# A change to a kernel

A Trainium2 kernel in raw Bass. Each change is traced through the code before it is run; then its result is given, and at the end why.

## The inputs

From the reference program:

~~~python
D_MODEL = 1024
BATCH = 1
SEQ = 256
DEPTH = 1
ATTN_HEADS = 8
ATTN_KV_HEADS = 2
ATTN_GROUP = ATTN_HEADS // ATTN_KV_HEADS
ATTN_HEAD_DIM = 64
ATTN_WIDTH = ATTN_HEADS * ATTN_HEAD_DIM
KV_WIDTH = ATTN_KV_HEADS * ATTN_HEAD_DIM
WINDOW = 128
ATTN_BLOCK = 128
HGRN_HEADS = 4
HGRN_DK = 128
HGRN_DV = 128
HGRN_WIDTH = HGRN_HEADS * HGRN_DK
HGRN_V_WIDTH = HGRN_HEADS * HGRN_DV
HGRN_CHUNK = 32
N_BRANCHES = 2
IN_WIDTH = ATTN_WIDTH + 2 * KV_WIDTH + 2 * HGRN_WIDTH + 2 * HGRN_V_WIDTH + N_BRANCHES * D_MODEL
PEER_HEADS = 8
PEER_N_KEYS = 128
PEER_N_EXPERTS = PEER_N_KEYS * PEER_N_KEYS
PEER_KEY_DIM = 128
PEER_TOPK = 16
PEER_TOKEN_BLOCK = 128
EPS = 1e-6
MASK_VALUE = -1e30
N_MEM = 256
D_MIX = D_MODEL
D_A = D_MIX // 4
D_B = D_MIX // 4
D_C = D_MIX // 2
H_A = 4
H_B = 4
H_C = 4
DH_A = D_A // H_A
DH_B = D_B // H_B
DH_C = D_C // H_C
CHUNK = 128
CONV_B = 31
CONV_C = 4
CONV_F = 3
N_XHEADS = 4
DH_X = D_MODEL // N_XHEADS
D_FF = ((8 * D_MODEL // 3 + 255) // 256) * 256
def setup_inputs(seed=0):
    out = dict(first_inputs(seed))
    for name, value in second_inputs(seed + 1).items():
        if name != "x":
            out[name + "_2"] = value
    return out
def setup_inputs(seed=0):
    import zlib
    import numpy as np
    out = dict(_drawn_inputs(seed))
    spreads = {}
    factors = {'hgrn_lb_logits': 3.351,
     'norm_mix_g_2': 2.989,
     'b_igate_2': 64.0,
     'ln_a_g_2': 8.0,
     'ln_a_b_2': 8.0,
     'conv_b_b_2': 4.061,
     'gn_b_g_2': 8.0,
     'gn_b_b_2': 8.0,
     'conv_c_b_2': 3.574,
     'hn_c_g_2': 7.824,
     'skip_c_2': 8.0,
     'norm_x_g_2': 8.0,
     'norm_mem_g_2': 8.0,
     'norm_ffn_g_2': 11.962,
     'conv_f_b_2': 17.227,
     'final_g_2': 7.844}
    for name, (base, spread) in spreads.items():
        noise = np.random.default_rng([zlib.crc32(name.encode()), seed]).standard_normal(out[name].shape)
        drawn = base * np.exp(spread * noise) if base else spread * noise
        out[name] = __import__('jax').numpy.asarray(drawn.astype(out[name].dtype))
    for name, factor in factors.items():
        out[name] = (out[name] * factor).astype(out[name].dtype)
    return out
~~~

## The kernel

This version passes the check below. Parts that the changes do not touch are left out, as marked.

~~~python
from contextlib import ExitStack
import numpy as np
import concourse.bass as bass
from concourse import mybir
ALU = mybir.AluOpType
ACT = mybir.ActivationFunctionType
# ... lines 7 to 12 stand in the diff
P = 128
D = 1024
T = 256
TB = 2
KD = D // P
DFF = 2816
EPS = 1e-6
LN_EPS = 1e-5
NEG = -1e30
UNIT = 1024
NRAW = 4
# ... lines 24 to 29 stand in the diff
    ("w_in_g", 16),
    ("w_ap", 4),
    ("w_hp", 4),
    ("w_out", 8),
    ("w_pq", 16),
    ("u", 128),
    ("v", 128),
# ... lines 37 to 54 left out
CON1 = [("hmask", 128), ("mean128", 128), ("reset", 1024), ("lb", 8), ("g_hgrn", 1), ("sinks", 8)]
CON0 = [("dist", 256), ("wmask", 256)]
CON2 = [
    ("mean64", 128), ("mean128", 128), ("ones", 128), ("causal", 128), ("sel", 512), ("lng", 256), ("lnb", 256),
# ... lines 59 to 75 left out
def pair_table():
    stages = [
        ("w_in_t", 0, 18, 2, "ev_act"), ("w_in_g", 0, 16, 2, "ev_act"), ("w_ap", 0, 4, 1, "ev_dve"),
        ("w_hp", 0, 4, 1, "ev_dve"), ("w_pq", 0, 16, 2, "ev_act"), ("u", 0, 128, 2, "ev_act"),
        ("w_xk", 0, 6, 2, "ev_act"), ("w2_t", 0, 8, 2, "ev_act"), ("w2_o", 0, 4, 2, "ev_act"),
        ("w2_v", 0, 2, 2, "ev_act"), ("w2_u", 0, 2, 2, "ev_act"), ("w_xk2", 0, 2, 2, "ev_act"),
        ("w_xq", 0, 8, 2, "ev_act"), ("w_up", 0, 44, 2, "ev_dve"),
    ]
    last, freed, first, n = [], [], {}, {"ev_act": 0, "ev_dve": 0}
# ... lines 85 to 91 left out
PAIR_LAST, PAIR_FREED, PAIR = pair_table()
# ... lines 93 to 113 left out
hi lo_dve lo_pool w acc0 acc1 ev_act ev_dve
n_sq n_sum n_rstd n_scaled n_tr n_hi n_lo r_add final half
sig lb_dve lb_act at_bias at_pe at_act at_dve hi_ev hg_pe hg_act hg_dve mg_sum mg_hi mg_lo
sc_pe sc_act rt_pe rt_act rt_dve g_og g_pe g_mul ca_hi ca_lo
# ... lines 118 to 128 left out
class Side:
    def __init__(self):
        self.lists, self.marks = [[], [], [], []], set()
    def step(self, n=1):
        for _ in range(n):
            for z in self.lists:
                went = False
                while z and not went:
                    try:
                        next(z[0])
                        went = True
                    except StopIteration:
                        z.pop(0)
    def drain(self):
        while any(self.lists):
            self.step()
    def until(self, mark):
        while mark not in self.marks:
            self.step()
def build(nc, x, mem, wdram, keep_d, con0_d, con1_d, con2_d, keys_d, w2c_d, gf_d, gf2_d, out):
    ctx = ExitStack()
    with ctx:
        def sb(name, n, dt=F32, c=ctx):
            return c.enter_context(nc.sbuf_tensor(name, [P, n], dt))
        def sem(name):
            return ctx.enter_context(nc.semaphore(name))
        banks = [ctx.enter_context(nc.psum_tensor(f"bank{i}", [P, 512], F32)) for i in range(8)]
        raw = [sb(f"raw{i}", UNIT) for i in range(NRAW)]
        whi = [sb(f"whi{i}", UNIT, F32R) for i in range(NSPL)]
        wlo = [sb(f"wlo{i}", UNIT, F32R) for i in range(NSPL)]
        keep = sb("keep", NKEEP)
        xres = sb("xres", 2048)
        hTh = sb("hTh", 2048, F32R)
        hTl = sb("hTl", 2048, F32R)
        small = sb("small", 256)
        with ExitStack() as c:
# ... lines 165 to 177 stand in the diff
            R1 = (sb("R1h", 4096, F32R, c), sb("R1l", 4096, F32R, c))
        with ExitStack() as c:
            A2 = sb("A2", 32768, c=c)
        with ExitStack() as c:
            R3 = (sb("R3h", 4096, F32R, c), sb("R3l", 4096, F32R, c))
            A3 = sb("A3", 24576, c=c)
        A4 = sb("A4", 8192)
        R4 = (sb("R4h", 5632, F32R), sb("R4l", 5632, F32R))
# ... lines 186 to 197 left out
        def t4(ap, a, b):
            return ap.rearrange("p (a b c) -> p a b c", a=a, b=b)
# ... lines 200 to 213 left out
        hTv = (t3(hTh[:, :], KD), t3(hTl[:, :], KD))
# ... lines 215 to 217 left out
        q_s = a1(1536, 1024)
# ... lines 219 to 229 left out
        h_b = a1(9728, 1024)
# ... lines 231 to 234 left out
        h_sq = a1(14848, 1024)
# ... lines 236 to 240 left out
        C1 = pick(A1, c1_at, OFF1)
# ... lines 242 to 249 left out
        yo = scr[:, 0:1024]
        kdT = h_kdn.rearrange("p (b h d) -> p b h d", b=2, h=4)
        AT = h_AT.rearrange("p (b h t) -> p b h t", b=2, h=4)
        hSv = h_S.rearrange("p (h n v) -> p h n v", h=4, n=8)
        hiv = hi_s.rearrange("p (b h v) -> p b h v", b=2, h=4)
# ... lines 255 to 305 left out
        rows = a3(14848, 2304)
        conv_o = A3[:, NCON2:NCON2 + 512]
        conv_p = A3[:, NCON2 + 512:NCON2 + 1024]
        ksc = t3(a3(17152, 512), 4)
        cn = t3(a3(17664, 516), 4)
        comb = t3(a3(18180, 516), 4)
# ... lines 312 to 319 stand in the diff
        hst = small[:, 84:132]
        hmv = t3(small[:, 132:148], 8)
        dn, hq, hs, hb = (small[:, o:o + 8] for o in (148, 156, 164, 208))
        stg = small[:, 176:208]
        def row_(i):
            return rows[0:4, i * T:i * T + T]
# ... lines 326 to 328 left out
        p2 = t4(a3(8192, 2048), 4, 2)
# ... lines 330 to 334 left out
        cF = A4[:, 1024:2048]
        gfin2 = A4[:, 6144:7168]
        aF = two((R4[0][:, :], R4[1][:, :]), 22)
        def gate_bank(half, g):
            return 4 * half + (g + 3 * half) % 4
        def W(i):
# ... lines 341 to 347 stand in the diff
                    e.wait_ge(*free[b])
                free[b] = None
            def mm(o, l, r, st=True, sp_=True):
                return e.matmul(o, l, r, start=st, stop=sp_, skip_group_check=True)
            def three(o, a, b, start, stop):
                mm(o, a[0], b[0], start, False)
                mm(o, a[0], b[1], False, False)
                return mm(o, a[1], b[0], False, stop)
            def tr(o, i):
                k = i.shape[0]
# ... lines 358 to 362 left out
            def norm_pe(j, src, bks=(0, 1, 2, 3)):
                for b in range(TB):
                    for k2 in range(4):
                        if b == 0:
                            use(bks[k2])
# ... lines 368 to 376 left out
            def lin_T(u0, units, src, K, first=None, after=None, steps=(1,)):
                per = KD // K
                for u in range(units):
                    i = u0 + u
                    wv = [z.rearrange("p (n k c) -> p n k c", n=per, k=K) for z in unit(i)]
                    for j in range(per):
                        n = u * per + j
                        q = pair[0]
                        bk = 4 + q % 3
                        if n % 2 == 0:
                            use(bk)
                        for k in range(K):
                            if n == 0 and first:
# ... lines 390 to 395 stand in the diff
                            pair[0] += 1
                    ins.then_inc(s["w"], 1)
                    if after:
                        after(u)
                    side.step(steps[(i + 1) % len(steps)])
            def lin_A(u0, src, K, N, bks, ready, pair=True):
                per, nh = UNIT // N, N // 512
                def block(u, b, wv, half=None):
                    for kk in range(per):
                        k = u * per + kk
                        for h in range(nh) if half is None else (half,):
                            if k == 0:
                                use(bks[b * nh + h])
                            ins = three(banks[bks[b * nh + h]][:, :], [z[:, k, b * P:(b + 1) * P] for z in src],
                                        [z[:, kk, h * 512:(h + 1) * 512] for z in wv], k == 0, k == K - 1)
                    return ins
                units = K // per
                for u in range(units - 2 if pair else units):
# ... lines 414 to 417 left out
                    side.step()
# ... lines 419 to 434 left out
                side.step()
            def attention(blk):
                nk, Sv, Ev, Bv, pTv = att_views(blk)
                a0, d0 = (0, 4)[blk], (0, 8)[blk]
                e.wait_ge(s["ev_act"], 3)
                for h2 in range(4):
                    use(h2)
                    pb = t3(banks[h2][:, :], 2)
                    for q in range(2):
                        h = 2 * h2 + q
                        kv, j = h // 4, h % 4
                        ins = mm(pb[:, q, 0:nk], aqT[64 * kv:64 * kv + 64, j, blk * P:(blk + 1) * P],
# ... lines 447 to 449 left out
                for _ in range(5):
                    yield
                for kv in range(2):
                    for a in range(blk + 1):
                        g = kv * (blk + 1) + a
                        e.wait_ge(s["at_dve"], d0 + 6 + kv)
                        use(g)
# ... lines 457 to 463 left out
                use(bo)
                po = banks[bo]
                for kv in range(2):
                    for j in range(4):
                        for a in range(blk + 1):
                            ins = mm(po[64 * kv:64 * kv + 64, j * P:(j + 1) * P],
                                     av[:, a * P + 64 * kv:a * P + 64 * kv + 64], pTv[kv][:, a, j, :], a == 0, a == blk)
# ... lines 471 to 476 stand in the diff
                e.wait_ge(s["hg_dve"], 9)
                for b in range(TB):
                    use(b)
                    for h in range(4):
                        ins = tr(banks[b][:, h * P:(h + 1) * P], h_kd[:, h * T + b * P:h * T + (b + 1) * P])
                    ins.then_inc(s["hg_pe"], 1)
                    free[b] = (s["hg_act"], 6 + b)
                for b in range(TB):
                    use(2 + b)
                    for h in range(4):
                        ins = mm(banks[2 + b][:, h * P:(h + 1) * P], h_kinv[:, h * T + b * P:h * T + (b + 1) * P],
# ... lines 488 to 525 stand in the diff
                    yield
                e.wait_ge(s["rt_dve"], 4 * b + 2)
                use(b)
                for q, z in enumerate([sel_i[0], sel_i[1], bex]):
                    ins = tr(banks[b][:, q * P:(q + 1) * P], z)
                ins.then_inc(s["rt_pe"], 1)
                free[b] = (s["rt_dve"], 4 * b + 3)
# ... lines 533 to 539 stand in the diff
                    yield
# ... lines 541 to 549 stand in the diff
            def mem_norm():
                for _ in range(4 + 2 + 2):
                    yield
                norm_pe(2, mscr, (4, 5, 6, 7))
                yield
                for _ in range(4):
                    yield
# ... lines 557 to 563 left out
            def gate_rows():
                e.wait_ge(s["wg_lo"], 1)
                use(0)
                for k in range(KD):
                    ins = three(banks[0][0:36, 0:256], [z[:, 36 * k:36 * k + 36] for z in wgp],
                                [z[:, k, :] for z in hTv], k == 0, k == KD - 1)
                ins.then_inc(s["gr_pe"], 1)
                free[0] = (s["gr_dve"], 1)
                for _ in range(7):
# ... lines 573 to 575 left out
                use(1)
# ... lines 577 to 582 left out
            def mixer_a():
# ... lines 584 to 587 left out
                use(7)
                for h in range(4):
                    for b in range(TB):
                        o = (h // 2) * 256 + b * P
                        ins = mm(banks[7][64 * (h % 2):64 * (h % 2) + 64, o:o + P],
# ... lines 593 to 598 left out
            def mixer_b():
                yield
                for _ in B_TAPS:
# ... lines 602 to 604 left out
                use(7)
                mm(banks[7][:, :], C2("mean64"), conv_o).then_inc(s["mb_pe"], 1)
# ... lines 607 to 610 left out
                mm(banks[7][:, :], C2("mean64"), conv_p).then_inc(s["mb_pe"], 1)
# ... lines 612 to 616 left out
            def mixer_c():
# ... lines 618 to 670 left out
                for h in range(4):
# ... lines 672 to 676 left out
                    mm(banks[h][:, 258:387], qTm[:, h, P:T], cn[:, h, :]).then_inc(s["hd_pe"], 1)
# ... lines 678 to 694 left out
            def cross():
                for h2 in range(2):
                    while pair[0] - PAIR["w_xq"] < 2 * (h2 + 1):
                        yield
                    for b in range(TB):
                        e.wait_ge(s["ev_act"], PAIR_FREED[PAIR["w_xq"] + 2 * h2 + 1][1])
                        use(b)
                        pb = t3(banks[b][:, :], 2)
                        for q in range(2):
                            for k in range(2):
                                ins = mm(pb[:, q, :], qT2[:, 2 * (2 * h2 + q) + k, b * P:(b + 1) * P],
# ... lines 706 to 709 left out
                    for b in range(TB):
                        e.wait_ge(s["cr_dve"], 6 * h2 + 2 * b + 2)
                        use(2 + b)
# ... lines 713 to 719 left out
                    for i in range(2):
                        h = 2 * h2 + i
                        e.wait_ge(s["cr_act"], 6 * h2 + 4)
                        use(i)
                        for j in range(2):
                            for a in range(2):
                                ins = mm(banks[i][:, j * 256:(j + 1) * 256],
# ... lines 727 to 734 left out
            lin_T(BASE["w_in_t"], 4, hTv, KD, normed(0))
            e.wait_ge(s_con1, 16)
            i = BASE["w_in_t"] + 4
            use(6)
            wv = [t3(z, KD) for z in unit(i)]
            for k in range(KD):
                ins = three(banks[6][:, 0:256], [z[:, k, :] for z in wv], [z[:, k, :] for z in hTv], k == 0, k == KD - 1)
            ins.then_inc(s["w"], 1)
            wv = [t3(z, KD) for z in unit(i + 1)]
            for b in range(TB):
                for k in range(KD):
                    ins = three(banks[6][:, 256 + b * P:256 + (b + 1) * P], [z[:, k, b * P:(b + 1) * P] for z in hTv],
                                [z[:, k, :] for z in wv], k == 0, k == KD - 1)
            ins.then_inc(s["w"], 1)
            free[6] = (s["ev_act"], 3)
            pair[0] += 1
            side.lists[0] += [attention(0), attention(1)]
            lin_T(BASE["w_in_t"] + 6, 8, hTv, KD)
            side.lists[1].append(hgrn())
            lin_T(BASE["w_in_t"] + 14, 4, hTv, KD)
            lin_A(BASE["w_in_hi"], hTv, KD, 512, (5, 6), lambda k: None, False)
            free[5], free[6] = (s["hi_ev"], 1), (s["hi_ev"], 2)
            lin_T(BASE["w_in_g"], 16, hTv, KD)
# ... lines 758 to 764 stand in the diff
                free[i] = (s["r_add"], i + 1)
            norm_pe(1, scr)
            lin_T(BASE["w_pq"], 16, hTv, KD, normed(1))
            e.wait_ge(s["ev_act"], PAIR_FREED[PAIR["w_pq"] + 7][1])
            e.wait_ge(s_keys, 16)
            for b in range(TB):
                for g in range(4):
                    use(g)
                    for q in range(4):
                        ins = mm(banks[g][:, q * P:(q + 1) * P], qT[:, 4 * g + q, b * P:(b + 1) * P],
# ... lines 775 to 778 left out
            lin_T(BASE["u"], 62, hTv, KD, steps=U1_STEPS)
            side.drain()
            side.lists[0] += [gates(0), gates(1)]
            lin_T(BASE["u"] + 62, 66, hTv, KD)
            for i in range(4):
                use(i)
            for n in range(128):
# ... lines 786 to 810 left out
                side.step()
                if n == 72:
                    side.lists[0].append(mem_norm())
            for i in range(4):
                free[i] = (s["r_add"], 4 + i + 1)
            side.lists[0].append(bridge())
            side.step()
            lin_T(BASE["w_xk"], 6, mT, KD, lambda k: e.wait_ge(s["n_lo"], 24) if k == 0 else None)
# ... lines 819 to 874 left out
        def act_program(e):
# ... lines 876 to 878 left out
            def act(o, i, func, **kw):
                return e.activation(o, i, func, **kw)
# ... lines 881 to 914 left out
            def lin_A(u0, units, per=1, ready=None, hold=False, pair=True):
                for u in range(units):
# ... lines 917 to 920 left out
                    if not pair or u != units - 2:
                        side.step()
# ... lines 923 to 953 left out
            def hgrn():
                for _ in range(5):
                    yield
                e.wait_ge(s["hg_dve"], 4)
                act(scr[:, 0:1024], f_s, ACT.Ln).then_inc(s["hg_act"], 1)
                for _ in range(4):
                    yield
                bl = h_b.rearrange("p (n c) -> p n c", c=32)[:, :, 31:32]
                e.wait_ge(s["hg_dve"], 5)
                act(eb, h_b, ACT.Exp).then_inc(s["hg_act"], 1)
                act(h_kinv, h_b, ACT.Exp, scale=-1.0).then_inc(s["hg_act"], 1)
                yield
                act(decay.unsqueeze(2), bl, ACT.Exp).then_inc(s["hg_act"], 1)
                e.wait_ge(s["hg_dve"], 6)
                act(h_kd, h_kd, ACT.Exp).then_inc(s["hg_act"], 1)
                yield
                yield
                for b in range(TB):
# ... lines 972 to 985 stand in the diff
                e.wait_ge(own.sem, own.n)
# ... lines 987 to 993 stand in the diff
                for _ in range(6):
                    yield
                for z in range(2):
# ... lines 997 to 1005 stand in the diff
                    act(z, z, ACT.Sigmoid).then_inc(s["sig"], 1)
                    yield
            def routing(b):
                for _ in range(21):
                    yield
                e.wait_ge(s["rt_dve"], 4 * b + 1)
                act(bex, bex, ACT.Exp).then_inc(s["rt_act"], 1)
                yield
                for _ in range(8):
                    yield
            def cut_acts(n):
                if n > 127:
                    return
                e.wait_ge(s["g_mul"], 32 if n < 64 else 64)
# ... lines 1020 to 1022 left out
            def mem_norm():
                e.wait_ge(s_mem, 32)
                e.wait_ge(s["ca_lo"], 72)
                for b in range(TB):
# ... lines 1027 to 1029 left out
                for _ in range(4):
# ... lines 1031 to 1035 left out
            def bridge():
                for b in range(TB):
                    residual_squares(1, scr3, (b,))
                    yield
                for b in range(TB):
# ... lines 1041 to 1069 left out
            def mixer_b():
# ... lines 1071 to 1075 left out
                act(conv_p, conv_o, ACT.Square).then_inc(s["mb_act"], 1)
# ... lines 1077 to 1178 left out
            def copy_to(dst, n0=0):
                return lambda n, pb: act(dst[:, n0 + n:n0 + n + 2, :], pb, ACT.Copy).then_inc(s["ev_act"], 1)
# ... lines 1181 to 1197 left out
            act(av, banks[6][:, 256:512], ACT.Copy).then_inc(s["ev_act"], 1)
            pair[0] += 1
            def take_in(n, pb):
                dst, func = [(q_s, ACT.Silu), (f_s, ACT.Sigmoid), (hg_s, ACT.Copy)][n // 4]
                act(t3(dst, 4)[:, n % 4:n % 4 + 2, :], pb, func).then_inc(s["ev_act"], 1)
# ... lines 1203 to 1207 left out
            for b in range(TB):
                e.wait_ge(s["w"], BASE["w_in_hi"] + 4)
                act(hi_s[:, b * 512:(b + 1) * 512], banks[5 + b][:, :], ACT.Copy).then_inc(s["hi_ev"], 1)
            def take_gate(n, pb):
                act(ga[:, n:n + 2, :] if n < 8 else gh[:, n - 8:n - 6, :], pb, ACT.Copy).then_inc(s["ev_act"], 1)
# ... lines 1213 to 1235 left out
            def gelu(n0):
                def f(n, pb):
                    if 256 * (n0 + n + 2) > 15872:
                        e.wait_ge(s["rt_dve"], 8)
                    act(acts[:, n0 + n:n0 + n + 2, :], pb, ACT.Gelu).then_inc(s["ev_act"], 1)
# ... lines 1241 to 1265 left out
            def take2(n0):
                def f(n, pb):
# ... lines 1268 to 1271 left out
                    act(dst, pb, func).then_inc(s["ev_act"], 1)
# ... lines 1273 to 1283 left out
            act(vg, banks[4 + pair[0] % 3][:, :], ACT.Gelu).then_inc(s["ev_act"], 1)
# ... lines 1285 to 1312 left out
            def ffn_copy(n, pb):
# ... lines 1314 to 1317 left out
                act(gF[:, z:z + T], pb[:, 0, :], ACT.Copy).then_inc(s["ff_a"], 1)
# ... lines 1319 to 1334 left out
        def dve_program(e):
# ... lines 1336 to 1338 left out
            def again():
                e.wait_ge(own.sem, own.n)
            def ts(o, i, s1, s2, op0, op1=ALU.bypass):
                if s2 is None:
                    return e.tensor_scalar(o, i, s1, None, op0)
                return e.tensor_scalar(o, i, s1, s2, op0, op1)
            def tt(o, a, b, op):
                return e.tensor_tensor(o, a, b, op)
            def stt(o, a, z, b, op0, op1):
                return e.scalar_tensor_tensor(o, a, z, b, op0, op1)
            def lo(i):
                if i < NU and LOW[i][0] == "lo_dve":
                    e.wait_ge(s["hi"], i + 1)
                    h, l = W(i)
                    tt(l, raw[i % NRAW][:, :], h.bitcast(F32), ALU.subtract).then_inc(s["lo_dve"], 1)
            def rms_sum(r, b):
                st = small[:, 4 * b:4 * b + 4]
                e.wait_ge(s["n_sq"], 4 * r + 2 * b + 2)
                ts(st[:, 3:4], st[:, 0:1], st[:, 1:2], EPS, ALU.add, ALU.add).then_inc(s["n_sum"], 1)
# ... lines 1358 to 1366 left out
            def norm_lo(j, gname, dst, k2, bks=(0, 1, 2, 3)):
                e.wait_ge(s["n_hi"], 8 * j + 2 * k2 + 2)
                for kk in range(2):
                    k = 2 * k2 + kk
                    stt(dst[1][:, k, :], banks[bks[k2]][:, kk * 256:(kk + 1) * 256], K_(gname, k, k + 1),
                        dst[0][:, k, :].bitcast(F32), ALU.mult, ALU.subtract).then_inc(s["n_lo"], 1)
# ... lines 1373 to 1423 left out
            def attention(blk):
# ... lines 1425 to 1440 left out
                ts(mx, mx, -1.0, None, ALU.mult).then_inc(s["at_dve"], 1)
# ... lines 1442 to 1449 left out
                for kv in range(2):
                    z = Ev[:, 4 * kv:4 * kv + 4, :]
                    tt(z, z, rc[:, 4 * kv:4 * kv + 4].unsqueeze(2).to_broadcast([P, 4, nk]), ALU.mult
# ... lines 1453 to 1457 left out
                tt(z[1], t3(banks[(2, 0)[blk]][:, :], 4), z[0].bitcast(F32), ALU.subtract).then_inc(s["at_dve"], 1)
                yield
            def hgrn():
                f4 = t3(f_s, 4)
                yield
                e.wait_ge(s["ev_act"], 7)
                for h in range(4):
                    if h == 2:
                        yield
                    ts(f4[:, h, :], f4[:, h, :], omlb[:, h:h + 1], lbv[:, h:h + 1], ALU.mult, ALU.add
                       ).then_inc(s["hg_dve"], 1)
                for _ in range(5):
                    yield
                e.wait_ge(s["hg_act"], 1)
                own(ts(f_s, f_s, -1.0, 1.0, ALU.mult, ALU.add))
                e.wait_ge(s["at_act"], 5)
                for z in range(2):
                    c = slice(512 * z, 512 * z + 512)
                    ins = e.tensor_tensor_scan(h_b[:, c], C1("reset")[:, c], scr[:, c], 0.0, ALU.mult, ALU.add)
# ... lines 1477 to 1479 left out
                ins.then_inc(s["hg_dve"], 1)
                e.wait_ge(s["at_pe"], 15)
                again()
                bl = h_b.rearrange("p (n c) -> p n c", c=32)[:, :, 31:32]
                e.wait_ge(s["hg_dve"], 5)
                tt(h_kd.rearrange("p (n c) -> p n c", c=32), bl.to_broadcast([P, 32, 32]),
                   h_b.rearrange("p (n c) -> p n c", c=32), ALU.subtract).then_inc(s["hg_dve"], 1)
                yield
                yield
                e.wait_ge(s["hg_act"], 2)
                tt(q_s, q_s, eb, ALU.mult).then_inc(s["hg_dve"], 1)
                e.wait_ge(s["hg_act"], 3)
                again()
                tt(h_kinv, h_kinv, f_s, ALU.mult).then_inc(s["hg_dve"], 1)
                yield
                e.wait_ge(s["hg_act"], 5)
                tt(h_kd, h_kd, f_s, ALU.mult).then_inc(s["hg_dve"], 1)
                e.wait_ge(s["at_pe"], 16)
                e.memset(h_AT, 0.0).then_inc(s["hg_dve"], 1)
                yield
                e.wait_ge(s["hg_dve"], 10)
                for b in range(TB):
                    e.wait_ge(s["hg_pe"], 3 + b)
                    e.copy_predicated(AT[:, b], C1("hmask").bitcast(I32).unsqueeze(1).to_broadcast([P, 4, P]),
# ... lines 1504 to 1510 stand in the diff
                    for h in range(4):
                        if n == 0:
                            ins = e.tensor_copy(hSv[:, h, 1, :], pb[:, h * P:(h + 1) * P])
                        else:
# ... lines 1515 to 1541 stand in the diff
            def top16(src, work, vals, idxs, n, per):
                again()
                for j in range(n):
                    ins = e.max(vals[:, j, 0:8], src[:, j, :])
                    if j == n - 1:
                        own(ins)
                    if j % per == per - 1:
# ... lines 1549 to 1571 left out
            def routing(b):
# ... lines 1573 to 1580 left out
                shape = [P, 8, 16, 16]
# ... lines 1582 to 1584 left out
                own(tt(t4(cand, 8, 16), vv[:, :, 0, :].unsqueeze(3).to_broadcast(shape),
                       v2p.unsqueeze(2).to_broadcast(shape), ALU.add))
# ... lines 1587 to 1592 left out
                ts(posu[:, 128:256].bitcast(U32), pall, 4, None, ALU.logical_shift_right)
                own(ts(posu[:, 256:384].bitcast(U32), pall, 15, None, ALU.bitwise_and))
                again()
                own(e.tensor_copy(posf, posu[:, 128:384].bitcast(U32)))
                tt(t3(bex, 8), bv, bv[:, :, 0:1].to_broadcast([P, 8, 16]), ALU.subtract).then_inc(s["rt_dve"], 1)
                yield
                for q in range(2):
# ... lines 1600 to 1602 left out
                    for g in range(4):
                        own(tt(t4(banks[g][:, :], 2, 16), ps[:, 2 * g:2 * g + 2, :].unsqueeze(3).to_broadcast(part),
                               banks[7][:, 0:16].unsqueeze(1).unsqueeze(1).to_broadcast(part), ALU.is_equal))
                    again()
                    for g in range(4):
                        own(tt(t4(oh2[:, g * 512:(g + 1) * 512], 2, 16), t4(banks[g][:, :], 2, 16),
                               iv[:, 2 * g:2 * g + 2, q, :].unsqueeze(2).to_broadcast(part), ALU.mult))
                    yield
                    again()
                    own(e.tensor_reduce(t3(sel_i[q], 8), t4(oh2, 8, 16), AX, ALU.add))
# ... lines 1613 to 1618 left out
                tt(t3(bex, 8), t3(bex, 8), scw[:, 392:400].unsqueeze(2).to_broadcast([P, 8, 16]), ALU.mult
                   ).then_inc(s["rt_dve"], 1)
                for _ in range(3):
                    yield
                e.wait_ge(s["rt_pe"], b + 1)
                e.tensor_copy(t3(iT[:, :], 3)[:, :, b * P:(b + 1) * P], t3(banks[b][:, 0:384], 3)
                              ).then_inc(s["rt_dve"], 1)
                gt = t3(iT[:, 2 * T + b * P:2 * T + (b + 1) * P], 64)
# ... lines 1627 to 1648 stand in the diff
                        e.wait_ge(s["g_pe"], G)
                    rows, cols_ = (z[:, t:t + OB].rearrange("p (m r) -> p m r", r=2) for z in (row_b, col_b))
                    shape = [P, OP, P, 2]
                    tt(o1, io.unsqueeze(1).to_broadcast(shape), rows.unsqueeze(2).to_broadcast(shape), ALU.is_equal)
                    shape = [P, OP, 64, 2]
                    if G:
# ... lines 1655 to 1671 stand in the diff
                    build(g)
                    yield
                    yield
                weigh(T // OB - 1)
            def cut_acts(n):
                if n > 127:
                    return
                e.wait_ge(s["ca_hi"], n + 1)
                tt(cut(1, n), acts[:, n, :], cut(0, n).bitcast(F32), ALU.subtract).then_inc(s["ca_lo"], 1)
            def mem_norm():
                for _ in range(4):
                    yield
                e.wait_ge(s_mem, 32)
                for b in range(TB):
# ... lines 1686 to 1710 left out
            def gate_rows():
                yield
                e.wait_ge(s["gr_pe"], 1)
                own(ts(li, banks[0][0:4, 0:256], C2("bi")[0:4, :], None, ALU.add))
                ts(t0, banks[0][32:36, 0:256], C2("bf")[0:4, :], None, ALU.add).then_inc(s["gr_dve"], 1)
                e.wait_ge(s["gr_dve"], 1)
                own(ts(lf, t0, 0.0, None, ALU.min))
                own(ts(t1, t0, 0.0, None, ALU.max))
                again()
                tt(t1, lf, t1, ALU.subtract).then_inc(s["gr_dve"], 1)
                yield
                e.wait_ge(s["gr_act"], 1)
                ts(t1, t1, 1.0, None, ALU.add).then_inc(s["gr_dve"], 1)
                yield
                e.wait_ge(s["gr_act"], 2)
                own(tt(lf, lf, t1, ALU.subtract))
# ... lines 1727 to 1745 left out
                ts(t0[:, P:T], pm[:, P:T], -1.0, mm_[:, P - 1:P], ALU.mult, ALU.add).then_inc(s["gr_dve"], 1)
# ... lines 1747 to 1752 left out
            def mixer_a():
                e.wait_ge(s["ev_act"], PAIR_FREED[PAIR["w2_v"]][1])
# ... lines 1755 to 1760 left out
                for z, o in zs:
                    again()
                    ts(o[:, 8:9], o[:, 7:8], LN_EPS, None, ALU.add).then_inc(s["ma_dve"], 1)
# ... lines 1764 to 1775 left out
                e.wait_ge(s["ev_act"], PAIR_FREED[PAIR["w2_u"]][1])
# ... lines 1777 to 1785 left out
                tt(yT[1][:, 0:2, :], ya, yT[0][:, 0:2, :].bitcast(F32), ALU.subtract).then_inc(s["ma_dve"], 1)
                side.marks.add("y_a")
                yield
            def mixer_b():
                e.wait_ge(s["ev_act"], PAIR_FREED[PAIR["w2_t"] + 1][1])
# ... lines 1791 to 1818 left out
                tt(conv_o, conv_o, banks[7][:, :], ALU.subtract).then_inc(s["mb_dve"], 1)
                yield
                e.wait_ge(s["mb_pe"], 2)
                ts(conv_p, banks[7][:, :], LN_EPS, None, ALU.add).then_inc(s["mb_dve"], 1)
# ... lines 1823 to 1833 left out
            def mixer_c():
                for j2 in range(2):
                    yield
                    yield
                    if j2 == 0:
                        e.wait_ge(s["ev_act"], PAIR_FREED[PAIR["w2_t"] + 2][1])
                    else:
                        e.wait_ge(s["ev_act"], PAIR_FREED[PAIR["w2_t"] + 3][1])
# ... lines 1842 to 1866 left out
                for h in range(4):
                    e.wait_ge(s["hd_act"], 11 + h)
                    pb = banks[h]
                    own(e.bn_stats(hst[:, 6 * h:6 * h + 6], pb[:, 0:P]))
                    own(e.tensor_copy(dn[:, h:h + 1], pb[:, P:P + 1]))
                    tt(comb[:, h, :], comb[:, h, :], pb[:, 129:258], ALU.add).then_inc(s["hd_dve"], 1)
# ... lines 1873 to 1890 left out
                ts(hq, hq, LN_EPS, None, ALU.add).then_inc(s["hd_dve"], 1)
# ... lines 1892 to 1895 left out
                stt(hb, hmv[:, :, 0], -1.0, hs, ALU.mult, ALU.mult).then_inc(s["hd_dve"], 1)
# ... lines 1897 to 1902 left out
                e.wait_ge(s["ev_act"], PAIR_FREED[PAIR["w2_o"] + 1][1])
# ... lines 1904 to 1915 left out
                for j in range(2):
                    e.wait_ge(s["hd_act"], 19 + j)
                    y = [a[:, 4 + 2 * j:6 + 2 * j, :] for a in yT]
                    tt(y[1], xcT[:, 2 * j:2 * j + 2, :], y[0].bitcast(F32), ALU.subtract).then_inc(s["hd_dve"], 1)
                side.marks.update(("y_c0", "y_c1"))
                yield
            def cross():
                for h2 in range(2):
                    while pair[0] - PAIR["w_xq"] < 2 * (h2 + 1):
                        yield
                    for b in range(TB):
# ... lines 1927 to 1931 left out
                        ts(nm, mx, -1.0 / 16.0, None, ALU.mult).then_inc(s["cr_dve"], 1)
# ... lines 1933 to 1939 left out
                    for i in range(2):
# ... lines 1941 to 1943 left out
                        tt(y[1], t3(banks[i][:, :], 2), y[0].bitcast(F32), ALU.subtract).then_inc(s["cr_dve"], 1)
# ... lines 1945 to 1962 left out
            tt(lbs[:, 8:12], l1, lbs[:, 0:4], ALU.subtract).then_inc(s["lb_dve"], 1)
# ... lines 1964 to 1982 left out
            def merge_a(n, pb):
                e.wait_ge(s["sig"], 3 + n // 2)
                tt(ga[:, n:n + 2, :], ga[:, n:n + 2, :], pb, ALU.mult).then_inc(s["ev_dve"], 1)
            def merge_h(n, pb):
                e.wait_ge(s["sig"], 7 + n // 2)
                tt(gh[:, n:n + 2, :], gh[:, n:n + 2, :], pb, ALU.mult).then_inc(s["ev_dve"], 1)
# ... lines 1989 to 2030 left out
            tt(wgp[1][:, :], C2("wgate"), wgp[0][:, :].bitcast(F32), ALU.subtract).then_inc(s["wg_lo"], 1)
            e.tensor_copy(identb, ident).then_inc(s["mask"], 1)
# ... lines 2033 to 2097 left out
        def pool_program(e):
            side = Side()
            own = Own(s["own_pool"])
            def lo(i):
                if i < NU and LOW[i][0] == "lo_pool":
                    e.wait_ge(s["hi"], i + 1)
                    h, l = W(i)
                    e.tensor_tensor(l, raw[i % NRAW][:, :], h.bitcast(F32), ALU.subtract).then_inc(s["lo_pool"], 1)
# ... lines 2106 to 2114 left out
            def mixer_c():
                e.wait_ge(s["hd_dve"], 7)
                e.tensor_tensor(hq, hq, mhalf.to_broadcast([P, 8]), ALU.pow).then_inc(s["hd_pool"], 1)
# ... lines 2118 to 2218 left out
        def _(e):
            sp_program(e)
        @block.tensor
        def _(e):
            pe_program(e)
        @block.vector
        def _(e):
            dve_program(e)
        @block.scalar
        def _(e):
            act_program(e)
        @block.gpsimd
        def _(e):
# ... lines 2232 to 2253 left out
def tiles_T(w):
    K, N = w.shape[0] // P, w.shape[1] // P
# ... lines 2256 to 2258 left out
def tiles_A(w):
    K, N = w.shape[0] // P, w.shape[1]
# ... lines 2261 to 2277 left out
    s["w_in_g"] = tiles_T(w[:, 2816:4864])
# ... lines 2279 to 2344 left out
~~~

## The check

Each version is built for the chip and then run in the instruction-level simulator with its race detector on. The run must end, and the outputs must be finite and agree with the reference within bounds. A version can fail by a data race, a semaphore race, a deadlock, NaN or inf, wrong values, a read of memory that it has not written, or a refusal by the build. The simulator fills memory that was never written with NaN and refuses most reads of bytes that still belong to an earlier tile.

## Change 1, to the kernel above

~~~diff
--- before.py
+++ after.py
@@ -7,6 +7,7 @@
 F32 = mybir.dt.float32
 F32R = mybir.dt.float32r
 BF16 = mybir.dt.bfloat16
+F16 = mybir.dt.float16
 U32 = mybir.dt.uint32
 I32 = mybir.dt.int32
 AX = mybir.AxisListType.X
@@ -24,6 +25,7 @@
 NSPL = 3
 OB = 8
 OP = OB // 2
+GATE_UP = 2.0 ** 15
 STREAMS = [
     ("w_in_t", 18),
     ("w_in_hi", 4),
@@ -165,13 +167,13 @@
             iT = sb("iT", 3 * T, c=c)
         with ExitStack() as c:
             wgp = (sb("wgh", 8 * 36, F32R, c), sb("wgl", 8 * 36, F32R, c))
-        oh1 = sb("oh1", OB * P, BF16)
-        og_eq = sb("og_eq", OB * 64, BF16)
-        og = sb("og", 3 * OB * 64, BF16)
-        gate3 = sb("gate3", 3 * T, BF16)
-        row_b = sb("row_b", T, BF16)
-        col_b = sb("col_b", T, BF16)
-        iota_b = sb("iota_b", P * 2, BF16)
+        oh1 = sb("oh1", OB * P, F16)
+        og_eq = sb("og_eq", OB * 64, F16)
+        og = sb("og", 2 * OB * 64, F16)
+        gate2 = sb("gate2", 2 * T, F16)
+        row_b = sb("row_b", T, F16)
+        col_b = sb("col_b", T, F16)
+        iota_b = sb("iota_b", P * 2, F16)
         first_cut = (sb("first_h", 2 * T, F32R), sb("first_l", 2 * T, F32R))
         with ExitStack() as c:
             A1 = sb("A1", 24576, c=c)
@@ -312,8 +314,8 @@
         knm = t3(a3(18696, 512), 4)
         Em = t4(hm, 4, 2)
         hn = t4(hm2, 4, 2)
-        identb = og[:, 0:P]
-        maskb = og[:, P:5 * P]
+        identb = og[:, 0:P].bitcast(BF16)
+        maskb = og[:, P:5 * P].bitcast(BF16)
         wsT = C2("wsT")
         cols20 = small[:, 64:84]
         Rc, emc, wic = cols20[:, 0:8], cols20[:, 8:16], cols20[:, 16:20]
@@ -341,7 +343,7 @@
             return whi[i % NSPL][:, :], wlo[i % NSPL][:, :]
         def pe_program(e):
             free = [None] * 8
-            side = Side()
+            side, mid = Side(), Side()
             pair = [0]
             def use(b):
                 if free[b]:
@@ -390,6 +392,8 @@
                                 first(k)
                             ins = three(banks[bk][:, (n % 2) * 256:(n % 2 + 1) * 256], [z[:, j, k, :] for z in wv],
                                         [z[:, k, :] for z in src], k == 0, k == K - 1)
+                            if 2 * (j * K + k + 1) == KD:
+                                mid.step()
                         if n % 2:
                             by, n_ev = PAIR_FREED[q]
                             free[bk] = (s[by], n_ev)
@@ -471,6 +475,43 @@
                 ins.then_inc(s["at_pe"], 1)
                 free[bo] = (s["at_dve"], d0 + 8)
                 yield
+            def hgrn_rec(n):
+                b, r = n // 4, 32 * (n % 4)
+                e.wait_ge(s["hg_act"], 7)
+                e.wait_ge(s["hi_ev"], 2)
+                use(n % 3)
+                for h in range(4):
+                    ins = mm(banks[n % 3][:, h * P:(h + 1) * P], kdT[r:r + 32, b, h, :], hiv[r:r + 32, b, h, :])
+                ins.then_inc(s["hg_pe"], 1)
+                free[n % 3] = (s["hg_dve"], 13 + n)
+            def hgrn_inner(z):
+                e.wait_ge(s["hg_dve"], 12)
+                bk = (7, 3)[z]
+                use(bk)
+                for q in range(2):
+                    for b in range(TB):
+                        mm(banks[bk][:, q * T + b * P:q * T + (b + 1) * P], hiv[:, b, 2 * z + q, :], AT[:, b, 2 * z + q, :],
+                           q == 0 and b == 0, False)
+            def hgrn_out(n):
+                e.wait_ge(s["hg_dve"], 12 + n)
+                for z in range(2):
+                    for q in range(2):
+                        h = 2 * z + q
+                        ins = mm(banks[(7, 3)[z]][:, q * T + n * 32:q * T + n * 32 + 32], hSv[:, h, n, :],
+                                 q_s[:, h * T + n * 32:h * T + n * 32 + 32], False, n == 7)
+                    if n == 7:
+                        ins.then_inc(s["hg_pe"], 1)
+            def hgrn_mid():
+                for n in (0, 2, 4):
+                    hgrn_rec(n)
+                    yield
+                hgrn_rec(6)
+                hgrn_out(1)
+                hgrn_out(2)
+                yield
+                hgrn_out(5)
+                hgrn_out(6)
+                yield
             def hgrn():
                 for _ in range(12):
                     yield
@@ -488,38 +529,28 @@
                                  q_s[:, h * T + b * P:h * T + (b + 1) * P])
                     ins.then_inc(s["hg_pe"], 1)
                     free[2 + b] = (s["hg_dve"], 11 + b)
-                yield
-                e.wait_ge(s["hg_act"], 7)
-                e.wait_ge(s["hi_ev"], 2)
-                for n in range(7):
-                    b, r = n // 4, 32 * (n % 4)
-                    use(n % 4)
-                    for h in range(4):
-                        ins = mm(banks[n % 4][:, h * P:(h + 1) * P], kdT[r:r + 32, b, h, :], hiv[r:r + 32, b, h, :])
-                    ins.then_inc(s["hg_pe"], 1)
-                    free[n % 4] = (s["hg_dve"], 13 + n)
-                    yield
-                e.wait_ge(s["hg_dve"], 19)
-                for h in range(4):
-                    bk = (3, 0, 1, 2)[h]
-                    use(bk)
-                    pb = banks[bk]
-                    for b in range(TB):
-                        mm(pb[:, b * P:(b + 1) * P], hiv[:, b, h, :], AT[:, b, h, :], b == 0, False)
-                    for n in range(1, 8):
-                        ins = mm(pb[:, n * 32:(n + 1) * 32], hSv[:, h, n, :],
-                                 q_s[:, h * T + n * 32:h * T + n * 32 + 32], False, n == 7)
-                    ins.then_inc(s["hg_pe"], 1)
-                    free[bk] = (s["hg_dve"], 20 + h)
-                yield
-                yield
-                e.wait_ge(s["hg_act"], 8)
-                for h2 in range(2):
-                    bk = (3, 0)[h2]
-                    use(bk)
-                    mm(banks[bk][:, :], C1("mean128"), h_sq[:, h2 * 512:(h2 + 1) * 512]).then_inc(s["hg_pe"], 1)
-                    free[bk] = (s["hg_dve"], 24 + h2)
-                yield
+                mid.lists[0].append(hgrn_mid())
+                yield
+                hgrn_rec(1)
+                yield
+                hgrn_rec(3)
+                hgrn_inner(0)
+                yield
+                hgrn_rec(5)
+                hgrn_inner(1)
+                yield
+                hgrn_out(3)
+                hgrn_out(4)
+                yield
+                hgrn_out(7)
+                free[7], free[3] = (s["hg_dve"], 20), (s["hg_dve"], 21)
+                yield
+                yield
+                for z in range(2):
+                    e.wait_ge(s["hg_act"], 8 + z)
+                    use(1 + z)
+                    mm(banks[1 + z][:, :], C1("mean128"), h_sq[:, z * 512:(z + 1) * 512]).then_inc(s["hg_pe"], 1)
+                    free[1 + z] = (s["hg_dve"], 22 + z)
                 yield
             def routing(b):
                 for _ in range(29):
@@ -533,7 +564,7 @@
                 yield
             def gates(half):
                 o1 = t4(oh1[:, :], OP, P)
-                o3 = og[:, :].rearrange("p (m j i r) -> p m j i r", m=OP, j=3, r=2)
+                o2 = og[:, :].rearrange("p (m j i r) -> p m j i r", m=OP, j=2, r=2)
                 for g in range(T // OB):
                     G = 32 * half + g
                     bk = gate_bank(half, g)
@@ -541,9 +572,9 @@
                     e.wait_ge(s["g_og"], G + 1)
                     use(bk)
                     for q in range(OB):
-                        for j in range(3):
-                            ins = mm(banks[bk][:, q * 64:(q + 1) * 64], o1[:, q // 2, :, q % 2], o3[:, q // 2, j, :, q % 2],
-                                     j == 0, j == 2)
+                        for j in range(2):
+                            ins = mm(banks[bk][:, q * 64:(q + 1) * 64], o1[:, q // 2, :, q % 2], o2[:, q // 2, j, :, q % 2],
+                                     j == 0, j == 1)
                     ins.then_inc(s["g_pe"], 1)
                     free[bk] = (s["g_mul"], G + 1)
                     yield
@@ -758,7 +789,7 @@
             e.wait_ge(s["at_dve"], 16)
             lin_T(BASE["w_ap"], 4, yaT, 4)
             side.drain()
-            e.wait_ge(s["hg_dve"], 27)
+            e.wait_ge(s["hg_dve"], 25)
             lin_T(BASE["w_hp"], 4, yhT, 4)
             lin_A(BASE["w_out"], mrg, KD, D, (0, 1, 2, 3), lambda k: e.wait_ge(s["mg_lo"], k // 2 + 1))
             for i in range(4):
@@ -972,14 +1003,16 @@
                     e.wait_ge(s["hg_pe"], b + 1)
                     act(kdT[:, b], t3(banks[b][:, :], 4), ACT.Copy).then_inc(s["hg_act"], 1)
                 yield
-                for n in range(7):
-                    yield
-                e.wait_ge(s["hg_dve"], 23)
-                act(h_sq, yo, ACT.Square).then_inc(s["hg_act"], 1)
-                for _ in range(3):
+                for _ in range(5):
                     yield
                 for z in range(2):
-                    e.wait_ge(s["hg_dve"], 24 + z)
+                    e.wait_ge(s["hg_dve"], 20 + z)
+                    act(h_sq[:, z * 512:(z + 1) * 512], yo[:, z * 512:(z + 1) * 512], ACT.Square).then_inc(s["hg_act"], 1)
+                yield
+                yield
+                e.preload_act_table_set("natural_log_exp_and_others")
+                for z in range(2):
+                    e.wait_ge(s["hg_dve"], 22 + z)
                     c = slice(512 * z, 512 * z + 512)
                     own(act(h_b[:, c], h_b[:, c], ACT.Ln))
                 yield
@@ -987,7 +1020,7 @@
                 act(h_b, h_b, ACT.Exp, scale=-0.5).then_inc(s["hg_act"], 1)
                 yield
                 yield
-                e.wait_ge(s["hg_dve"], 26)
+                e.wait_ge(s["hg_dve"], 24)
                 act(yhT[0].rearrange("p a b -> p (a b)"), yo, ACT.Copy).then_inc(s["hg_act"], 1)
                 yield
             def late_gates():
@@ -997,9 +1030,8 @@
                     c = slice(512 * z, 512 * z + 512)
                     act(hg_s[:, c], hg_s[:, c], ACT.Silu).then_inc(s["sig"], 1)
                     yield
-                yield
                 for n in range(8):
-                    if n == 6:
+                    if n == 4:
                         yield
                         yield
                     z = (ga if n < 4 else gh)[:, 2 * (n % 4):2 * (n % 4) + 2, :]
@@ -1504,7 +1536,7 @@
                                       t3(banks[2 + b][:, :], 4)).then_inc(s["hg_dve"], 1)
                 yield
                 for n in range(7):
-                    pb = banks[n % 4]
+                    pb = banks[n % 3]
                     e.wait_ge(s["hg_pe"], 5 + n)
                     if n:
                         e.wait_ge(s["hg_dve"], 12 + n)
@@ -1515,27 +1547,28 @@
                             ins = stt(hSv[:, h, n + 1, :], hSv[:, h, n, :], decay[:, h * 8 + n:h * 8 + n + 1],
                                       pb[:, h * P:(h + 1) * P], ALU.mult, ALU.add)
                     ins.then_inc(s["hg_dve"], 1)
-                    yield
-                for h in range(4):
-                    e.wait_ge(s["hg_pe"], 12 + h)
-                    e.tensor_copy(yo[:, h * T:(h + 1) * T], banks[(3, 0, 1, 2)[h]][:, 0:256]).then_inc(s["hg_dve"], 1)
-                yield
-                yield
-                for h2 in range(2):
-                    e.wait_ge(s["hg_pe"], 16 + h2)
-                    ts(h_b[:, h2 * 512:(h2 + 1) * 512], banks[(3, 0)[h2]][:, :], EPS, None, ALU.add
-                       ).then_inc(s["hg_dve"], 1)
-                e.wait_ge(s["hg_act"], 8)
+                    if n % 2:
+                        yield
+                yield
+                for z in range(2):
+                    e.wait_ge(s["hg_pe"], 12 + z)
+                    e.tensor_copy(yo[:, z * 512:(z + 1) * 512], banks[(7, 3)[z]][:, :]).then_inc(s["hg_dve"], 1)
+                yield
+                yield
+                for z in range(2):
+                    e.wait_ge(s["hg_pe"], 14 + z)
+                    ts(h_b[:, z * 512:(z + 1) * 512], banks[1 + z][:, :], EPS, None, ALU.add).then_inc(s["hg_dve"], 1)
+                e.wait_ge(s["hg_act"], 9)
                 e.wait_ge(s["sig"], 2)
                 own(tt(yo, yo, hg_s, ALU.mult))
                 for _ in range(3):
                     yield
-                e.wait_ge(s["hg_act"], 9)
+                e.wait_ge(s["hg_act"], 10)
                 again()
                 stt(yo, yo, C1("g_hgrn"), h_b, ALU.mult, ALU.mult).then_inc(s["hg_dve"], 1)
                 yield
                 yield
-                e.wait_ge(s["hg_act"], 10)
+                e.wait_ge(s["hg_act"], 11)
                 tt(yhT[1].rearrange("p a b -> p (a b)"), yo, yhT[0].rearrange("p a b -> p (a b)").bitcast(F32),
                    ALU.subtract).then_inc(s["hg_dve"], 1)
                 yield
@@ -1627,22 +1660,19 @@
                 e.wait_ge(s["rt_dve"], 4 * b + 3)
                 e.tensor_copy(row_b[:, b * P:(b + 1) * P], iT[:, b * P:(b + 1) * P])
                 e.tensor_copy(col_b[:, b * P:(b + 1) * P], iT[:, T + b * P:T + (b + 1) * P])
-                for j in range(3):
-                    gj = gate3[:, :].rearrange("p (m j r) -> p m j r", j=3, r=2)[:, 64 * b:64 * b + 64, j, :]
-                    if j < 2:
-                        own(e.tensor_copy(gj, gt))
-                        again()
-                        own(tt(gt, gt, gj, ALU.subtract))
-                        again()
-                    else:
-                        e.tensor_copy(gj, gt).then_inc(s["rt_dve"], 1)
+                g2 = gate2[:, :].rearrange("p (m j r) -> p m j r", j=2, r=2)[:, 64 * b:64 * b + 64, :, :]
+                own(ts(gt, gt, GATE_UP, None, ALU.mult))
+                again()
+                own(e.tensor_copy(g2[:, :, 0, :], gt))
+                again()
+                tt(g2[:, :, 1, :], gt, g2[:, :, 0, :], ALU.subtract).then_inc(s["rt_dve"], 1)
                 yield
             def gates(half):
                 lo64 = 64 * half
                 e.wait_ge(s["rt_dve"], 8)
-                o1, o3 = t4(oh1[:, :], OP, P), og[:, :].rearrange("p (m j i r) -> p m j i r", m=OP, j=3, r=2)
+                o1, o2 = t4(oh1[:, :], OP, P), og[:, :].rearrange("p (m j i r) -> p m j i r", m=OP, j=2, r=2)
                 eq, io = t4(og_eq[:, :], OP, 64), t3(iota_b[:, :], P)
-                gv = gate3[:, :].rearrange("p (m j r) -> p m j r", j=3, r=2)
+                gv = gate2[:, :].rearrange("p (m j r) -> p m j r", j=2, r=2)
                 def build(g):
                     G, t = 32 * half + g, g * OB
                     if G:
@@ -1655,17 +1685,17 @@
                         e.wait_ge(s["g_og"], G)
                     own(tt(eq, io[:, lo64:lo64 + 64, :].unsqueeze(1).to_broadcast(shape),
                            cols_.unsqueeze(2).to_broadcast(shape), ALU.is_equal))
-                    shape = [P, OP, 3, 64, 2]
+                    shape = [P, OP, 2, 64, 2]
                     again()
-                    tt(o3, eq.unsqueeze(2).to_broadcast(shape),
+                    tt(o2, eq.unsqueeze(2).to_broadcast(shape),
                        gv[:, t // 2:t // 2 + OP, :, :].unsqueeze(3).to_broadcast(shape), ALU.mult).then_inc(s["g_og"], 1)
                 def weigh(g):
                     G, t = 32 * half + g, g * OB
                     e.wait_ge(s["ev_act"], PAIR_FREED[PAIR["u"] + 31 + 32 * half][1])
                     e.wait_ge(s["g_pe"], G + 1)
                     sl = acts[:, lo64:lo64 + 64, t:t + OB]
-                    tt(sl, sl, banks[gate_bank(half, g)][:, :].rearrange("p (t i) -> p i t", t=OB), ALU.mult
-                       ).then_inc(s["g_mul"], 1)
+                    stt(sl, banks[gate_bank(half, g)][:, :].rearrange("p (t i) -> p i t", t=OB), 1.0 / GATE_UP, sl,
+                        ALU.mult, ALU.mult).then_inc(s["g_mul"], 1)
                 for g in range(T // OB):
                     if g:
                         weigh(g - 1)
~~~

### Trace

1. Inventory, in diff order.
   - `F16`, `GATE_UP = 2**15`.
   - `oh1`, `og_eq`, `og`, `row_b`, `col_b`, `iota_b` go from BF16 to F16. `og` shrinks to 1024 elements, and `gate2` (512) replaces `gate3` (768).
   - `identb`, `maskb` become bitcasts.
   - PE gets `mid`, stepped in `lin_T`.
   - PE `hgrn` is split into `hgrn_rec/inner/out/mid`: recurrence banks 0-2, outputs in banks 7 and 3, means in banks 1 and 2.
   - PE `gates` uses two terms.
   - The wait before `w_hp` drops from 27 to 25.
   - ACT `hgrn` squares in halves, preloads a table and uses renumbered waits. `late_gates` yields move.
   - DVE `hgrn`: state reads `banks[n % 3]`, two yo copies, new counts.
   - DVE routing tail, gate build, `weigh`.

2. Semaphore `hg_pe`. Two transposes and two AT groups give 4. Seven `hgrn_rec` calls give 5..11, and DVE waits `5 + n`. `hgrn_out(7)` increments after z=0 (12) and z=1 (13), and DVE waits `12 + z`. The means give 14 and 15, and DVE waits `14 + z`. This needs rec(0)..rec(6) issued in order (step 4).

3. Semaphores `hg_dve` and `hg_act`.
   - `hg_dve` is 12 after the two `copy_predicated`. State n makes it 13+n (19 at n=6), yo copies 20 and 21, means 22 and 23, the `stt` 24, the last `tt` 25. `free[n % 3] = 13 + n`, `free[7]/free[3] = 20/21`, ACT waits 20+z, 22+z, 24, and PE waits 25: all agree.
   - `hg_act` is 7 after kdT, squares 8 and 9, Exp 10, yhT 11. PE waits `8 + z`; DVE waits 9, 10, 11. Closed.

4. Does interleaving keep recurrence order? With KD=8, K=8, `2 * (j * K + k + 1) == KD` is true once per unit, at k=3. Let U be the unit whose side step runs the transposes and appends `hgrn_mid`.
   - U+1: mid rec 0, side rec 1.
   - U+2: mid rec 2, side rec 3 and inner(0).
   - U+3: mid rec 4, side rec 5 and inner(1).
   - U+4: mid rec 6, out 1, out 2; side out 3, out 4.
   - U+5: mid out 5, out 6; side out 7.
   
   `lin_A` has no mid step. `hgrn()` is appended before 4 units of `w_in_t` and 4 of `w_in_hi`, and 12 yields precede the body, so U falls near unit 4 of the 16 in `w_in_g`. Everything through U+5 lies inside that `lin_T`. Even one extra hidden side step in `lin_A` only moves U to unit 3. Order holds.

5. Can the tighter waits deadlock? Let D be the DVE slot of state 0. Old PE waited `hg_dve` 19 (slot D+6) at the end of U+8, so slot D+k finished without anything past the end of U+2+k.
   - New rec(3), end of U+2, needs 13: slot D. Rec(4), middle of U+3, needs 14: slot D. Rec(5), end of U+3, needs 15: slot D+1. Rec(6), middle of U+4, needs 16: slot D+1.
   - out(6), middle of U+5, needs 18: slot D+2. out(7), end of U+5, needs 19: slot D+3.
   - Conversely slot D waits `hg_pe` 6, issued at the end of U+1, where old rec(0) stood. D+1 and D+2 match the ends of U+2 and U+3. The copies in D+4 need U+5, and the means in D+6 need U+7, the old offsets.
   - rec(0) in the middle of U+1 needs `hg_act` 7. ACT runs kdT after 12 yields, as PE does, so it sits in slot U and needs no result of U+1, if both generators are appended at the same unit; the ACT append is left out.
   
   No cycle in the printed schedule.

6. ACT slots, with A holding kdT. Squares run at A+6, after the copies in D+4 (A+5). Ln runs at A+8, Exp at A+9, yhT at A+11; DVE's `stt` in D+9 aligns with A+10. These pairs are met in order. DVE now needs `sig` 2 three slots sooner. In `late_gates` the Silu pair sits at L+6 and L+7, and its new two-slot gap lies at L+12 and L+13. If that gap is meant for Ln and Exp, then L=A-4 and `sig` 2 arrives at A+3. The append line is left out, so this is likely rather than shown. In that placement sigmoid n runs at unit 8+n for n<4 and 10+n from n=4, while its evacuation needs unit 2n+1, so every read follows its write.

7. PSUM in banks 7 and 3. In `hgrn_inner` only q=0, b=0 starts; it covers all 128 output partitions. The Trainium skill's PSUM page says such a start clears bits over the whole bank on the quadrants written, and later writes overwrite where clear. So the four 128-column blocks overwrite once and `hgrn_out(n)` adds at `q*T + n*32` for n=1..7. No second start lands there, since `lin_T` uses 4..6 and rec uses 0..2. Columns for n=0 keep the intra term. Matmuls complete in program order, so increment 12 covers bank 7. Bank 3's earlier AT reader is covered by `use(3)`, `hg_dve` 12.

8. Does bank 7 hold something live? DVE routing reads `banks[7][:, 0:16]` as an index row. `hgrn_inner(0)` now overwrites those columns. If the row is written once at start, routing compares against recurrence outputs and selects wrong experts; if it is written in or after routing's start, which follows the PE finish of hgrn, nothing is lost. The writing line is left out. The suspicion stays open.

9. Do earlier squares overwrite live bytes? ACT writes `h_sq[:, 0:512]` once `hg_dve` is 20, while PE's z=1 out(7) may still read `hSv` and `q_s`. `q_s` is 1536..2559 and `h_sq` starts at 14848, so those are disjoint. The offset of `h_S` is left out. `yo` was already written while outs were in flight, at `hg_pe` 12, so that hazard is not new. DVE's in-place multiply of `yo` waits `hg_act` 9, after both squares.

10. Mean banks. `use(1)` waits 17 (state 4) and `use(2)` waits 18 (state 5). DVE adds EPS from `banks[1 + z]`, and `free` is 22 and 23. Matched; Ln waits 22+z per half.

11. F16 range. `bex` is an exponential of value minus maximum, then multiplied by `scw`, apparently the reciprocal sum, so gates are at most 1 and 32768 fits below 65504. The residual is at most 8 to 16 and is itself rounded to 11 bits, about 22 bits in all. Indices up to 127 are exact. The one-hot product is exact. `stt` multiplies by `1.0 / GATE_UP`, one PSUM and one SBUF tensor input, legal on VectorE. Scale and inverse match.

12. Shapes. `g2[:, :, 0, :]` is [128, 64, 2], as is `gt`; `own`/`again` separate scale, copy and subtract. `rt_dve` still ends at 4 per block. `o2` is 4·2·64·2 = 1024, exactly `og`; PE starts j=0 and stops j=1 in each 64-column block, and clearing bits leaves earlier blocks' data. `identb` and `maskb` need 640 of 1024 elements and both dtypes are 2 bytes. SBUF use falls.

13. Weighing. Counts, order, accumulation and scaling close on printed lines. The riskiest new access is the write of bank 7 by `hgrn_inner`; its release is `free[7] = 20`, but the writer of routing's index row in that bank is unseen. Wrong values from that row would be the first fault; an overlap of `h_sq` with `h_S` is second. Nothing printed fails, so a pass is forecast.

Verdict before the run: it passes the check (chance of passing: 73 in 100).

### Result

The version failed with a data race.

~~~text
RaceCondition: Single-core race (core 0)
READ(A1) without proper synchronization with prior op WRITE(A1) which is Activation instruction #118, but this READ is only synchronized with Activation instructions through #117.
Prior Instruction I-15331 : ACT Activation wait:S[s_w]>=38 out=[dt.float32@A1_set+9216:[[24576, 128], [1, 512]]] in=[dt.float32@bank5_set:[[512, 128], [1, 512]], 0, 1, 0] func=ActivationFunctionType.Copy  update:S[s_ev_act]++1
Current Instruction I-15344 : ACT Activation wait:S[s_w]>=40 out=[dt.float32@A1_set+9216:[[24576, 128], [1, 512]]] in=[dt.float32@A1_set+9216:[[24576, 128], [1, 512]], 0, 1, 0] func=ActivationFunctionType.Sigmoid  update:S[s_sig]++1
~~~

## Trying a fix

The message names two ScalarE instructions. The write waits `s_w` 38: the copy of the last `w_in_g` pair, units 36 and 37, from bank 5 into `gh[:, 6:8, :]`. The read is sigmoid n=7, after `s_w` 40. Unit 39's completion proves earlier ScalarE work only through #117; PE's reuse of bank 5, in unit 40, waits for that copy. `late_gates` used to put n=7 in slot L+18. Without the `yield` before the loop it lands in L+17, unit 39, two units after its evacuation. Step 6 placed it there too, but took issue order for completion. The other sigmoids trail theirs by three units or more. A repair must prove completion of the copy. Waiting on the pair's own `ev_act` count does so for every n and keeps the new slots.

~~~diff
--- before.py
+++ after.py
@@ -1036,4 +1036,5 @@
                         yield
                     z = (ga if n < 4 else gh)[:, 2 * (n % 4):2 * (n % 4) + 2, :]
+                    e.wait_ge(s["ev_act"], PAIR_FREED[PAIR["w_in_g"] + n][1])
                     act(z, z, ACT.Sigmoid).then_inc(s["sig"], 1)
                     yield
~~~

Sigmoid n reads exactly what pair n of `w_in_g` wrote, and each copy is issued at least two units earlier, so the wait can be met without later work and adds no cycle. No count or tile changes. The recurrence and its squares come before the failing read and likely ran clean. What remains is the unseen index row in bank 7, the float16 gates and the later weighing, which the race may have hidden. Chance of passing: 82 in 100.

The patched version passed the check.

The run confirms that the missing order was the fault; the patched version was not run on a chip. The added wait cures it: each sigmoid now waits for the increment of the copy whose bytes it reads. It gives up no part of the change, though ScalarE may now wait there. The Silu pair reads `hg_s`, which ScalarE also writes, with no printed `ev_act` wait; in the placement that step 6 inferred, it trails by many more units, and the same wait would fit there.

## Why change 1 failed

The deciding rule is the race message's: issue order on ScalarE does not make an earlier ScalarE write visible to a later read. A semaphore wait that proves the write complete, or an explicit drain, must stand between them.

Before the change the removed `yield` put sigmoid 7 behind `s_w` 41. That count includes pair 19, on bank 4 + 19 % 3 = 5, whose `use(bk)` waits for pair 16's `ev_act`. The bank's reuse was enough to give that order. Whether a chip is harmed is unclear: the Trainium skill's VectorE page measures stale reads between consecutive instructions, while these stand two units apart.

The trace in hindsight. Step 6 went wrong. It placed the sigmoids correctly, "10+n from n=4", and pair n's evacuation at "unit 2n+1", then closed with "so every read follows its write".

The printed code was enough to find the missing wait, though not to prove the race: the line that appends `late_gates` and the split waits on ScalarE are left out. With the placement that step 6 inferred, sigmoid 7 at unit 17 of `w_in_g` gives `s_w` 22 + 18 = 40. The lines `bk = 4 + q % 3`, `use(bk)` and `free[bk] = (s[by], n_ev)` then show that the bank proves pair 16's copy at 41 and not before. The loop itself had no wait on `ev_act`.

Step 13's "Nothing printed fails" falls with it. The doubts of steps 8 and 9, bank 7 and `h_sq`, stand on lines that the patch leaves alone, and the patched version met no fault there.

To carry over. When a change moves yields in interleaved per-engine streams, recompute for each moved read which semaphore proves its producer complete, same-engine producers included. A bank-reuse wait that ordered the pair by chance can be lost by moving one slot.
